# A change to a kernel

A Trainium2 kernel in raw Bass. Each change is traced through the code before it is run; then its result is given, and at the end why.

## The inputs

From the reference program:

~~~python
D_MODEL = 1024
BATCH = 1
SEQ = 256
DEPTH = 2
GRID_W = 64
CTX_LEN = 256
N_MIXERS = 2
N_ATTN_LAYERS = (DEPTH + 1) // 2
N_POOL_LAYERS = DEPTH // 2
N_MOD = 6
N_HEADS = 8
HEAD_DIM = 64
V_DIM = 2 * HEAD_DIM
ROPE_THETA = 10000.0
Q_BLOCK = 128
POOL_WINDOWS = (2, 4, 8, 16)
N_POOL_GROUPS = 4
POOL_GROUP_DIM = D_MODEL // N_POOL_GROUPS
N_EXPERTS = 32
N_EXPERT_GROUPS = 4
EXPERTS_PER_GROUP = N_EXPERTS // N_EXPERT_GROUPS
TOP_K = 2
D_EXPERT = D_MODEL // 2
MOE_BLOCK = 256
NORM_EPS = 1e-6
kernel_name = 'hybrid_diffattn_pool_moe_dit'
_drawn_inputs = setup_inputs
def setup_inputs(seed: int = 0) -> dict:
    key = jax.random.key(seed)
    ks = jax.random.split(key, 26)
    f32 = jnp.float32
    D = D_MODEL
    G = POOL_GROUP_DIM
    def nrm(k, shape, scale):
        return jax.random.normal(k, shape, f32) * scale
    return {
        'x': nrm(ks[0], (BATCH, SEQ, D), 1.0),
        'c': nrm(ks[1], (BATCH, D), 1.0),
        'ctx': nrm(ks[2], (BATCH, CTX_LEN, D), 1.0),
        'c_ctx': nrm(ks[3], (D,), 1.0),
        'ada_w': nrm(ks[4], (DEPTH, D, N_MOD * D), 0.5 * D ** -0.5),
        'ada_b': nrm(ks[5], (DEPTH, N_MOD * D), 0.01),
        'norm1_g': 1.0 + nrm(ks[6], (DEPTH, D), 0.05),
        'norm2_g': 1.0 + nrm(ks[7], (DEPTH, D), 0.05),
        'attn_w_in': nrm(ks[8], (N_ATTN_LAYERS, D, 3 * D), D ** -0.5),
        'attn_w_out': nrm(ks[9], (N_ATTN_LAYERS, N_HEADS * V_DIM, D), (N_HEADS * V_DIM) ** -0.5),
        'attn_q_gain': 1.0 + nrm(ks[10], (N_ATTN_LAYERS, HEAD_DIM), 0.05),
        'attn_k_gain': 1.0 + nrm(ks[11], (N_ATTN_LAYERS, HEAD_DIM), 0.05),
        'attn_lq1': nrm(ks[12], (N_ATTN_LAYERS, HEAD_DIM), 0.1),
        'attn_lk1': nrm(ks[13], (N_ATTN_LAYERS, HEAD_DIM), 0.1),
        'attn_lq2': nrm(ks[14], (N_ATTN_LAYERS, HEAD_DIM), 0.1),
        'attn_lk2': nrm(ks[15], (N_ATTN_LAYERS, HEAD_DIM), 0.1),
        'attn_sub_gain': 1.0 + nrm(ks[16], (N_ATTN_LAYERS, V_DIM), 0.05),
        'pool_w_in': nrm(ks[17], (N_POOL_LAYERS, D, D), D ** -0.5),
        'pool_w_group': nrm(ks[18], (N_POOL_LAYERS, N_POOL_GROUPS, G, G), G ** -0.5),
        'pool_scale': 1.0 + nrm(ks[19], (N_POOL_LAYERS, D), 0.1),
        'pool_w_out': nrm(ks[20], (N_POOL_LAYERS, D, D), D ** -0.5),
        'router_w': nrm(ks[21], (D, N_EXPERTS), D ** -0.5),
        'router_b': nrm(ks[22], (N_EXPERTS,), 0.01),
        'moe_w_gate': nrm(ks[23], (DEPTH, N_EXPERTS, D, D_EXPERT), D ** -0.5),
        'moe_w_up': nrm(ks[24], (DEPTH, N_EXPERTS, D, D_EXPERT), D ** -0.5),
        'moe_w_down': nrm(ks[25], (DEPTH, N_EXPERTS, D_EXPERT, D), D_EXPERT ** -0.5),
    }
def setup_inputs(seed=0):
    import zlib
    import numpy as np
    out = dict(_drawn_inputs(seed))
    spreads = {}
    factors = {'attn_q_gain': 5.665, 'attn_lq2': 8.0, 'router_b': 3.139}
    for name, (base, spread) in spreads.items():
        noise = np.random.default_rng([zlib.crc32(name.encode()), seed]).standard_normal(out[name].shape)
        drawn = base * np.exp(spread * noise) if base else spread * noise
        out[name] = jnp.asarray(drawn.astype(out[name].dtype))
    for name, factor in factors.items():
        out[name] = (out[name] * factor).astype(out[name].dtype)
    return out
~~~

## The kernel

This version passes the check below. Parts that the changes do not touch are left out, as marked.

~~~python
import math
from contextlib import ExitStack
import numpy as np
import concourse.bass as bass
from concourse import mybir
F32 = mybir.dt.float32
# ... lines 7 to 12 stand in the diff
P = 128
D = 1024
KC = D // P
SEQ = 256
NT = SEQ // P
HEADS, HD = 8, 64
EPS = 1e-6
LAM_INIT = 0.8 - 0.6 * math.exp(-0.3 * 0)
SCALE = HD ** -0.5
NE, NG, PER_G = 32, 4, 8
FF = 512
SLOTS = 64
OVER = (2 * SEQ) // (SLOTS + 1)
PAIR = 2 * SLOTS
BODY = 6
TURNS = NE // BODY
HALF = SEQ
WINDOWS = (2, 4, 8, 16)
POOL_ORDER = (6, 7, 4, 5, 2, 3, 0, 1)
PAD = max(WINDOWS) // 2
UP = SEQ + 2 * PAD
# ... lines 34 to 42 stand in the diff
V_C, V_N1, V_N2, V_PS, V_SUB, V_ADA = 0, 16, 32, 48, 56, 57
N_VEC = V_ADA + 64
R_QG, R_KG, R_LQ, R_RB = 0, 64, 128, 384
N_ROW = 416
OUT_SCALE = 1 - LAM_INIT
PE_BLOCKS = (0, 1, 9, 10)
ADA_AT = {1: 9, 3: 10}
UNIT_LOADS = ((0, 2, 9), (1, 3, 10), ("k", 4, 5, 6, 7))
LATE = (8, 11)
TURN = {i: n for n, i in enumerate((0, 1, 2, 3, 4, 5, 6, 7, 9, 10, 8, 11))}
COL_PARTS = (0, 1, 3, 4)
SPREAD_PARTS = (3, 4)
SPREAD_COLS = [V_N2, V_N2 + 8] + [V_ADA + 8 * (4 * l + q) for l in range(2) for q in (2, 3)]
def constants():
    c = np.zeros((P, N_CONST_D), np.float32)
    r = np.arange(P)
    c[:, C_ID:C_ID + P] = np.eye(P)
    c[:, C_TRI:C_TRI + P] = r[:, None] >= r[None, :]
# ... lines 61 to 68 stand in the diff
    inv = (10000.0 ** (-np.arange(0, half, 2, dtype=np.float32) / half)).astype(np.float32)
    t = np.arange(SEQ)
    ar = (t // 64).astype(np.float32)[:, None] * inv
    ac = (t % 64).astype(np.float32)[:, None] * inv
    cos = np.cos(np.concatenate([ar, ar, ac, ac], 1))
    sin = np.sin(np.concatenate([-ar, ar, -ac, ac], 1))
    rope = np.stack([cos, sin]).astype(np.float32).reshape(2, NT, P, HD).transpose(2, 0, 1, 3)
    n = np.stack([np.minimum(t + w // 2, SEQ) - np.maximum(t - w // 2, 0) for w in WINDOWS])
    inv_n = (np.float32(1) / n.astype(np.float32)).astype(np.float32)
    return c, np.ascontiguousarray(rope).reshape(P, -1), inv_n.reshape(1, -1)
def program(nc, x_d, ctx_d, ada_w, ada_b, w_in, w_out, pool_in, pool_grp, pool_out, router_w,
            w_gate, w_up, w_down, vec_d, row_d, const_d, rope_d, inv_n_d, out_d):
    stack = ExitStack()
    with stack:
        def sb(name, n, dt=F32):
            return stack.enter_context(nc.sbuf_tensor(name, [P, n], dt))
        def sem(name):
# ... lines 86 to 97 left out
        const = sb("const", N_CONST)
# ... lines 99 to 105 left out
        PS = stack.enter_context(nc.psum_tensor("PS", [P, 8, 512], F32))
        def bank(i, n=1):
            return PS[:, i, :] if n == 1 else PS[:, i:i + n, :].rearrange("p b n -> p (b n)")
        ident = const[:, C_ID:C_ID + P]
        tri = const[:, C_TRI:C_TRI + P]
        ones = const[:, C_ONES:C_ONES + P]
        count_w = const[:, C_COUNT:C_COUNT + P].bitcast(BF16)
# ... lines 113 to 156 left out
        rbias2 = rope_g[:, 256:288]
        x_cols = [x_sb[:, t, :].rearrange("p (q k) -> p k q", k=KC) for t in range(NT)]
        sg = HT[:, 2048:2304].rearrange("p (t n) -> p t n", t=NT)
        t_sb = HT[:, 2560:3072]
        t_last = KT[:, 0:512]
        silu_sb = HT[:, 3072:3328]
        h_sb = HT[:, 3328:3584]
        h_pairs = h_sb.rearrange("p (b q) -> p q b", b=2)
        picked = PICK[:, :].rearrange("p (t n) -> p t n", t=NT)
        part = [rope_g[:, 256 * a:256 * a + 256].rearrange("p (t n) -> p t n", t=NT) for a in range(2)]
        part_d = rope_g[:, :].rearrange("p (t n) -> p t n", t=NT)
        y_sb = TMP[:, 0:1024]
        route = sb("route", 20)
        pos, gate, pcur, dpos, dpos2 = (route[:, 4 * i:4 * i + 4] for i in range(5))
        first_slot = HT[:, 2304:2304 + NE + 8].bitcast(I32)
        mhalf = sb("mhalf", 16)
        def rt(i, n=64):
            return TMP[:, 64 * i:64 * i + n]
# ... lines 175 to 180 stand in the diff
                                                                      ((11, 0), slot[0][:, 8192:12288]), ((11, 1), slot[0][:, 8192:12288]))}
        pool_w = slot[2][:, 0:8192].rearrange("p (k n) -> p k n", k=KC)
        grp_w = slot[2][:, 8192:10240].rearrange("p (g i n) -> p g i n", g=4, i=2)
        pout_w = slot[0][:, 0:8192].rearrange("p (k n) -> p k n", k=KC)
        dT = KQH[:, 2064:4112].rearrange("p (b t) -> p b t", b=8)
        y1T = HT[:, 2048:4096].rearrange("p (b t) -> p b t", b=8)
        up = QT[:, 16:16 + 2 * UP].rearrange("p (i t) -> p i t", i=2)
        pool_sum = [TMP[:, 1024:1024 + 2 * UP].rearrange("p (i t) -> p i t", i=2),
                    QT[:, 16 + 2 * UP:16 + 4 * UP].rearrange("p (i t) -> p i t", i=2)]
        root_diag = QT[:, 1104:1104 + SEQ]
        root_row = QT[:, 1360:1360 + SEQ]
        shift_u = QT[:, 1616:1616 + KC]
        squares_out = HT[:, 2048:3072]
        inv_n = TMP[:, 0:1024].rearrange("p (g t) -> p g t", g=4)
        ss0, ms0 = stat[:, 0:4], stat[:, 4:8]
        ssn, msn = stat[:, 12:14], stat[:, 14:16]
        ssk, msk = stat[:, 18:34], stat[:, 34:50]
# ... lines 198 to 208 left out
        def gather_bank(half, k):
            b = ((5, 6, 7, 3), (6, 7, 3, 2))[half][k % 4]
            return PS[:, b, 0:HALF]
# ... lines 212 to 223 left out
        unit_in = [[sem(f"unit_in_{u}_{half}") for half in range(2)] for u in range(3)]
        w_in_s = {n: sem(f"w{n}_in") for n in "vqo"}
        chain = sem("chain")
# ... lines 227 to 235 left out
        rt_mm, rt_sb, lg_ready, lg_exp, rt_sel, rt_cnt, routed = (sem(n) for n in ("rt_mm", "rt_sb", "lg_ready", "lg_exp", "rt_sel", "rt_cnt", "routed"))
# ... lines 237 to 244 left out
        end_dn_in = {e: [sem(f"end_dn_in_{e}_{a}") for a in range(2)] for e in (NE - 2, NE - 1)}
        end_first = sem("end_first")
        end_bank = (7, 5)
        class Layer:
            def __init__(self, l):
                self.l = l
                self.gu_in = [sem(f"gu_in{l}_{i}") for i in range(3)]
                self.gu2_in = [sem(f"gu2_in{l}_{i}") for i in range(3)]
                self.gu_half = sem(f"gu_half{l}")
                self.dn_in = [sem(f"dn_in{l}_{i}") for i in range(3)]
                (self.chosen, self.sg_ready, self.xw_ready, self.gu_done, self.silu_done, self.h_ready, self.tr_done, self.t_ready,
                 self.dn_done, self.y_v) = (
                    sem(f"{n}{l}") for n in ("chosen", "sg_ready", "xw_ready", "gu_done", "silu_done", "h_ready", "tr_done", "t_ready",
# ... lines 258 to 265 left out
        def _(sp):
# ... lines 267 to 388 left out
        def _(pool):
# ... lines 390 to 397 left out
            nc.gpsimd.tensor_copy(count_w, const[:, C_TRI:C_TRI + 2 * P]).then_inc(pool_consts, 1)
# ... lines 399 to 430 left out
            for t in range(NT):
                inverse_root(12 + t, msn[:, t:t + 1])
            windows(layers[0])
            for t in range(NT):
                inverse_root(14 + t, msn[:, t:t + 1])
            for t in range(NT):
                inverse_root(16 + t, msn[:, t:t + 1])
            windows(layers[1])
        @block.tensor
        def _(pe):
            mm, tr = nc.tensor.matmul, nc.tensor.transpose
            def ada_mm(i, u):
# ... lines 443 to 446 left out
                for half in range(2):
                    pe.wait_ge(unit_in[u][half], 16 * UNIT_LOADS[u].index(i) + 16)
                    for c in range(2):
                        for j in range(4):
                            k = 2 * j + c
                            ins = mm(PS[32 * j:32 * j + 32, half, :], ccols[:, 32 * k:32 * k + 32],
# ... lines 453 to 474 left out
            def fin_product(i, k):
# ... lines 476 to 478 left out
                elif k % 4 == 3:
                    half = k // 4
                    ins = mm(bank(fin_bank(i) + half), ones, acc[:, 512 * half:512 * half + 512], start=True, stop=True)
# ... lines 482 to 485 left out
            for i in range(6):
                ins = mm(PS[:, 2 + i // 4, P * (i % 4):P * (i % 4) + P], spread_l[:, P * i:P * i + P], ident, start=True, stop=True)
            ins.then_inc(spread_mm, 1)
            def first_blocks(half):
                for i in range(2):
# ... lines 491 to 495 left out
                    for c in range(2):
                        for j in range(4):
                            k = 2 * j + c
                            ins = mm(PS[32 * j:32 * j + 32, i, :], ccols[:, 32 * k:32 * k + 32],
# ... lines 500 to 515 left out
            for _ in range(2):
                mm(bank(7), ident, unit(0)[:, 0, 0:512], start=True, stop=True)
            def first_keys(part):
                pe.wait_ge(unit_in[2][part], 16)
                for n in range(2):
                    for half in range(2):
                        for k in range(4 * part, 4 * part + 4):
                            if n == 0 and half == 0:
                                pe.wait_ge(h_x, KC + k + 1)
                            ins = mm(bank(4 + 2 * n + half), hT[:, k, P * n:P * n + P],
# ... lines 526 to 540 left out
            def proj(n):
# ... lines 542 to 546 left out
                for half in range(2):
                    for k in range(KC):
                        if n == 2 and half == 0:
                            pe.wait_ge(h_c, k + 1)
                        ins = mm(bank(4 + 2 * (n % 2) + half), hT[:, k, P * t:P * t + P],
# ... lines 552 to 565 left out
            def scores(u):
# ... lines 567 to 573 left out
                for m in range(2):
                    half = slice(HD * m, HD * m + HD)
                    ins = mm(bank(score_bank(u) + m), qT[half, h, P * qt:P * qt + P], kT[half, h, :], start=True, stop=True)
                ins.then_inc(scored, 1)
            def router_bias(L, b):
                pe.wait_ge(rw_in, 16 * (L.l + 1))
                for k in range(KC):
                    ins = mm(PS[:, b, 0:32], col(L.l, 3)[:, k:k + 1].broadcast_to([P, P]), rw[:, k, :], start=k == 0, stop=k == KC - 1)
# ... lines 582 to 601 left out
            def values_product(u):
# ... lines 603 to 606 left out
                for c in range(4):
                    ins = mm(PS[:, 3, 0:128], wT[:, u % 2, c, :], vals[:, c, P * h:P * h + P], start=c == 0, stop=c == 3)
                ins.then_inc(pv_done, 1)
            def project_outputs(q):
                for h in range(HEADS):
                    ins = mm(bank(4 + q), oT[:, h, P * (q // 2):P * (q // 2) + P],
# ... lines 613 to 653 left out
            def stay_busy(count, b):
                for _ in range(count):
                    mm(bank(b), ones, const[:, 0:512], start=True, stop=True)
# ... lines 657 to 670 left out
                        if k % 4 == 3:
                            ins.then_inc(xr_tr, 1)
            def route_products(L):
                pe.wait_ge(rw_ready, L.l + 1)
                pe.wait_ge(xr_v, L.l + 1)
                pe.wait_ge(xr_a, 3 * L.l + 3)
                for c in range(2):
                    for j in range(4):
                        ins = mm(PS[32 * j:32 * j + 32, 0, 0:256], rw[:, 2 * j + c, :], h2T[:, 2 * j + c, :],
                                 start=c == 0, stop=c == 1)
                ins.then_inc(rt_mm, 1)
                pe.wait_ge(rt_sb, L.l + 1)
                for t in range(NT):
                    ins = mm(PS[:, 1, 32 * t:32 * t + 32], part_lg[:, P * t:P * t + P],
                             const[:, C_STACK:C_STACK + 32], start=True, stop=True)
                ins.then_inc(rt_mm, 1)
# ... lines 687 to 699 stand in the diff
                for b in range(4):
                    ins = mm(bank(b), z[:, 0:128], z[:, :], start=not last, stop=last, skip_group_check=True)
                return ins
            def gather_high(half, k, t):
                part = xhi[:, t, P * k:P * k + P]
                mm(gather_bank(half, k), part, picked[:, t, :], start=t == 0, stop=False)
            def gather_low(half, k, t):
                part = xlo[:, t, P * k:P * k + P]
                return mm(gather_bank(half, k), part, picked[:, t, :], start=False, stop=t == NT - 1)
            def gate_up(s, xs, ks):
                for k in ks:
                    for f in range(2):
                        ins = mm(PS[64 * f:64 * f + 64, 4, :], xs[:, k, 0:SLOTS],
                                 gu_w[s][:, :, k, 256 * f:256 * f + 256], start=k == 0, stop=k == KC - 1)
                return ins
            def transposes(s2):
# ... lines 716 to 721 left out
            def down(s, turned=t_sb, b=6):
                for c in range(4):
                    a, j = divmod(c, 2)
                    lhs = turned[:, 256 + P * j + 64 * a:256 + P * j + 64 * a + 64]
                    for f in range(2):
                        ins = mm(PS[64 * f:64 * f + 64, b, :], lhs, dn_w[s][:, c, 512 * f:512 * f + 512],
                                 start=c == 0, stop=c == 3)
                return ins
            def down_half(s, a, turned, b):
                for c in (2 * a, 2 * a + 1):
                    lhs = turned[:, 256 + P * (c - 2 * a) + 64 * a:256 + P * (c - 2 * a) + 64 * a + 64]
                    for f in range(2):
                        ins = mm(PS[64 * f:64 * f + 64, b, :], lhs, dn_w[s][:, c, 512 * f:512 * f + 512],
                                 start=c == 0, stop=c == 3)
                return ins
            def end_down(s, a, f):
                for c in (2 * a, 2 * a + 1):
                    lhs = t_last[:, 256 + P * (c - 2 * a) + 64 * a:256 + P * (c - 2 * a) + 64 * a + 64]
                    for h in range(2):
                        n = 512 * f + 256 * h
                        ins = mm(PS[64 * h:64 * h + 64, end_bank[f], 0:256], lhs, dn_w[s][:, c, n:n + 256],
                                 start=c == 0, stop=c == 3)
                return ins
            def combine(L, y, f, done=None):
                pe.wait_ge(L.y_v, y + f + 1)
                for t in range(NT):
                    ins = mm(bank(2 * t + f), (t_sb if done is None else t_last)[:, P * t:P * t + P], y_sb[:, 512 * f:512 * f + 512], start=False,
                             stop=done is not None, skip_group_check=True)
# ... lines 750 to 780 left out
            def combine_overflow():
                for t in range(NT):
                    for f in range(2):
                        mm(bank(2 * t + f), t_sb[:, P * t:P * t + P], y_sb[:, 512 * f:512 * f + 512], start=False, stop=False,
                           skip_group_check=True)
# ... lines 786 to 890 left out
            for n, b in enumerate(POOL_ORDER):
# ... lines 892 to 895 left out
                for k in range(KC):
                    if n == 0:
                        pe.wait_ge((h2_v, h2_a)[k % 2], k // 2 + 1)
                    ins = mm(PS[:, n % 4, 0:SEQ + 1], pool_w[:, k, P * b:P * b + P], xa[:, k, :],
                             start=k == 0, stop=k == KC - 1)
                ins.then_inc(u_done, 1)
                if n == 0:
                    for t in range(NT):
                        pe.wait_ge(root_ready, t + 1)
                        ins = mm(PS[:, 4, P * t:P * t + P], ones, root_diag[:, P * t:P * t + P], start=True, stop=True)
# ... lines 906 to 909 left out
            for n, q in enumerate(POOL_ORDER):
# ... lines 911 to 914 left out
                for i in range(2):
                    ins = mm(PS[:, 4 + n % 4, 0:256], grp_w[:, g, i, P * ob:P * ob + P], dT[:, 2 * g + i, :],
# ... lines 917 to 920 left out
            for q in range(4):
                for n, k in enumerate(POOL_ORDER):
                    if q == 0:
                        pe.wait_ge(y1_ready, n + 1)
                    ins = mm(bank(q), y1T[:, k, P * (q // 2):P * (q // 2) + P],
# ... lines 926 to 931 left out
        def _(act):
            A = nc.scalar.activation
# ... lines 934 to 937 left out
            A(ccols[:, :].rearrange("p (k m) -> p m k", m=32)[:, 0:2, :],
              vec[:, V_C:V_C + 16].rearrange("p (m k) -> p m k", m=2), ACT.Silu).then_inc(silu_c, 1)
            act.wait_ge(x_in, 16)
            for t in range(NT):
                if t:
                    act.wait_ge(ss_ready, t)
                A(sq, x_sb[:, t, :], ACT.Square, accum_out=ss0[:, t:t + 1]).then_inc(ss_ready, 1)
# ... lines 945 to 953 left out
            act.dma_start(const[:, P:N_CONST], const_d[:, P:N_CONST]).then_inc(table_in, 16)
            act.wait_ge(ctx_in, 16)
            for t in range(NT):
                act.wait_ge(ss_ready, 2 + t)
                A(sq, ctx_sb[:, t, :], ACT.Square, accum_out=ss0[:, 2 + t:3 + t]).then_inc(ss_ready, 1)
# ... lines 959 to 967 left out
            for k in range(KC):
                act.wait_ge(xt, KC + k + 1)
                A(hT[:, k, 256:512], PS[:, 2 + k % 2, 0:256], ACT.Identity, bias=col(2, 1)[:, k:k + 1],
                  scale=col(2, 0)[:, k:k + 1]).then_inc(h_c, 1)
            A(lam_s, lam_s, ACT.Exp).then_inc(lam_exp, 1)
# ... lines 973 to 982 left out
            def exponentials(u):
# ... lines 984 to 987 left out
                for m in range(2):
                    ins = A(probs[:, b, m, :], bank(score_bank(u) + m), ACT.Exp, bias=ust(b, 2 + m),
                            accum_out=ust(b, 4 + m))
                ins.then_inc(exp_done, 1)
            def outputs(g):
                act.wait_ge(o_tr, g + 1)
                A(oT[:, 4 * (g % 2):4 * (g % 2) + 4, P * (g // 2):P * (g // 2) + P],
# ... lines 995 to 1018 left out
            def output_copy(u):
# ... lines 1020 to 1024 left out
                A(o_sb[:, u % 8, :], PS[:, 3, 0:128], ACT.Identity, scale=inv_z(u, 0)).then_inc(o_ready, 1)
                if u >= 1:
                    act.wait_ge(o_ready, 2 * u)
                A(PS[:, 3, 128:256], PS[:, 3, 0:128], ACT.Square, scale=inv_z(u, 0),
# ... lines 1029 to 1046 left out
            def square_tokens(n, t):
# ... lines 1048 to 1050 left out
                A(squares_out if n == 1 else bank(2 * t, 2), x_sb[:, t, :], ACT.Square, accum_out=ssn[:, t:t + 1]).then_inc(ssn_ready, 1)
            def norm_part():
                for k in range(1, KC, 2):
                    act.wait_ge(nt_tr, k + 1)
                    A(xa[:, k, 0:SEQ], PS[:, 4 + k % 4, 0:256], ACT.Identity, scale=col(1, 0)[:, k:k + 1]).then_inc(h2_a, 1)
                for t in range(NT):
                    square_tokens(1, t)
                act.wait_ge(ssn_ready, 4)
            def route_part(L):
                n = 2 * L.l
                def high_parts(t):
                    act.wait_ge(pow_done, 13 + 4 * L.l + t)
                    A(xhi[:, t, :].rearrange("p (k q) -> p k q", k=KC), x_cols[t], ACT.Identity, scale=msn[:, t:t + 1]).then_inc(xn_ready, 1)
                square_tokens(n, 0)
                high_parts(0)
                for b in range(3):
                    t, q = divmod(b, 2)
                    act.wait_ge(xr_tr, 4 * L.l + b + 1)
                    nc.scalar.copy(h2T[:, 4 * q:4 * q + 4, P * t:P * t + P], PS[:, 4 + b, :].rearrange("p (k n) -> p k n", k=4)).then_inc(xr_a, 1)
                square_tokens(n, 1)
# ... lines 1071 to 1077 stand in the diff
                A(dense[:, k, HALF * half:HALF * half + HALF], gather_bank(half, k), ACT.Identity,
                  bias=col(L.l, 3)[:, k:k + 1], scale=col(L.l, 2)[:, k:k + 1]).then_inc(xs_a, 1)
            def experts(L):
                for k in range(4):
                    spread(L, 0, k)
                act.wait_ge(L.gu_done, 1)
                A(silu_sb, PS[:, 4, 0:256], ACT.Silu).then_inc(L.silu_done, 1)
                spread(L, 1, 1)
                spread(L, 1, 3)
                act.wait_ge(L.tr_done, 1)
                nc.scalar.copy(t_sb[:, 256:512], PS[:, 5, 256:512]).then_inc(L.t_ready, 1)
                for k in range(5, KC, 2):
                    spread(L, 1, k)
                def step(e, c, last=False, first=False):
                    if not first:
                        act.wait_ge(L.tr_done, e + 1)
                        a = 256 * (1 - c % 2)
# ... lines 1095 to 1097 left out
                    if not last:
                        act.wait_ge(L.gu_done, e + 2)
                        act.wait_ge(L.h_ready, e + 1)
                        A(silu_sb, PS[:, 4, 0:256], ACT.Silu).then_inc(L.silu_done, 1)
                step(0, 0, first=True)
# ... lines 1103 to 1107 left out
                with act.If(n_ov > 0):
                    with act.Fori(0, OVER) as i:
                        with act.If(i < n_ov):
                            act.wait_ge(L.ov_pe, 2 * i + 1)
                            A(silu_sb, PS[:, 4, 0:256], ACT.Silu).then_inc(L.ov_act, 1)
# ... lines 1113 to 1120 left out
            for n, b in enumerate(POOL_ORDER):
                act.wait_ge(up_raw, n + 1)
                u = up[:, n % 2, PAD:PAD + SEQ]
                A(u, u, ACT.Identity, bias=shift_u[:, n:n + 1]).then_inc(up_ready, 1)
            for n, q in enumerate(POOL_ORDER):
                act.wait_ge(y1_done, n + 1)
                A(y1T[:, q, :], PS[:, 4 + n % 4, 0:256], ACT.Identity, scale=vec[:, V_PS + q:V_PS + q + 1]).then_inc(y1_ready, 1)
# ... lines 1128 to 1135 left out
        def _(dve):
            V = nc.vector
            linked = [0]
            def link(ins):
                linked[0] += 1
                ins.then_inc(chain, 1)
                dve.wait_ge(chain, linked[0])
            V.memset(ccols[:, :], 0.0).then_inc(zeroed, 1)
            dve.wait_ge(vec_in, 16)
            for i, c in enumerate(SPREAD_COLS):
                ins = V.tensor_copy(spread_l[:, P * i:P * i + P].rearrange("p (a b) -> p a b", b=16),
                                    vec[:, c:c + 8].unsqueeze(2).broadcast_to([P, KC, 16]))
# ... lines 1148 to 1159 left out
            def mod_use(i):
# ... lines 1161 to 1174 left out
                if i in PE_BLOCKS:
                    for m in range(who):
                        ins = V.reduce_sum(nt_tmp[:, 8 * m:8 * m + 8], parts[:, :, :, m], AX)
                    link(ins)
                else:
                    link(V.reduce_sum(nt_tmp[:, 0:8], bank(0, 2).rearrange("p (k n) -> p k n", k=KC), AX))
                q = COL_PARTS.index(p)
                for m in range(who):
                    to = col(2 if m else l, (1, 0, 3, 2)[q])
                    s = nt_tmp[:, 8 * m:8 * m + 8]
                    if q % 2 == 0:
                        ins = V.tensor_tensor(to, s, bias_col(i), ALU.add)
                    else:
                        ins = V.tensor_tensor(nt_tmp[:, 16 + 8 * m:24 + 8 * m], s, bias_col(i), ALU.add)
                if q % 2:
                    link(ins)
                    v0 = (V_N1 if q == 1 else V_N2) + 8 * l
                    for m in range(who):
                        to = col(2 if m else l, (1, 0, 3, 2)[q])
                        ins = V.scalar_tensor_tensor(to, nt_tmp[:, 16 + 8 * m:24 + 8 * m], 1.0, vec[:, v0:v0 + 8], ALU.add, ALU.mult)
# ... lines 1195 to 1233 left out
            def first_use(half):
                dve.wait_ge(mod_fin, half + 1)
                ks = slice(4 * half, 4 * half + 4)
                for i in range(2):
                    parts = bank(i).rearrange("p (k j m) -> p k j m", k=4, j=4)
                    for m in range(2):
                        ins = V.reduce_sum(nt_tmp[:, 8 * i + 4 * m:8 * i + 4 * m + 4], parts[:, :, :, m], AX)
# ... lines 1241 to 1257 left out
            for i in range(6):
                ins = V.tensor_tensor(spread_t[:, i], PS[:, 2 + i // 4, P * (i % 4):P * (i % 4) + P].rearrange("p (b k) -> p b k", b=16),
                                      diag.unsqueeze(2).broadcast_to([P, 16, KC]), ALU.mult)
            ins.then_inc(spread_used, 1)
            dve.wait_ge(spread_used, 1)
            for i, c in enumerate(SPREAD_COLS):
                V.reduce_sum(vec[:, c:c + 8], spread_t[:, i].rearrange("p b k -> p k b"), AX)
# ... lines 1265 to 1268 left out
            for a, r in ((0, R_QG), (2, R_KG)):
                g = rows[:, r:r + HD]
                V.tensor_tensor(tab[:, a], rope_raw[:, 0], g.unsqueeze(1).broadcast_to([P, NT, HD]), ALU.mult)
                gh = g.rearrange("p (q h n) -> p q h n", q=2, h=2)
                for t in range(NT):
                    to = tab[:, a + 1, t].rearrange("p (q h n) -> p q h n", q=2, h=2)
                    of = rope_raw[:, 1, t].rearrange("p (q h n) -> p q h n", q=2, h=2)
                    for h in range(2):
                        V.tensor_tensor(to[:, :, h], of[:, :, h], gh[:, :, 1 - h], ALU.mult)
# ... lines 1278 to 1281 left out
            V.reduce_sum(lam_s, lt, AX)
# ... lines 1283 to 1285 left out
            link(V.scalar_tensor_tensor(neglam, lam_s[:, 1:2], -LAM_INIT, lam_s[:, 0:1], ALU.add, ALU.subtract))
            def kq_item(m):
# ... lines 1288 to 1292 left out
                link(V.reduce_sum(ssk, sq.rearrange("p (h d) -> p h d", d=HD), AX))
                V.tensor_scalar(msk, ssk, 1.0 / HD, EPS, ALU.mult, ALU.add).then_inc(ms_ready, 1)
                if turned:
# ... lines 1296 to 1299 left out
                    V.tensor_tensor(ra.rearrange("p (h d) -> p h d", d=HD), raw.rearrange("p (h d) -> p h d", d=HD),
                                    tab[:, a, t].unsqueeze(1).broadcast_to([P, 16, HD]), ALU.mult)
                    for s in range(2):
                        ins = V.tensor_tensor(b4[:, :, :, s], r4[:, :, :, 1 - s],
                                              sn[:, :, s].unsqueeze(1).broadcast_to([P, 16, 2, 16]), ALU.mult)
                    link(ins)
                    link(V.tensor_tensor(ra, ra, rb, ALU.add))
                else:
                    link(V.tensor_tensor(ra.rearrange("p (h d) -> p h d", d=HD), raw.rearrange("p (h d) -> p h d", d=HD),
                                         rows[:, R_KG:R_KG + HD].unsqueeze(1).broadcast_to([P, 16, HD]), ALU.mult))
# ... lines 1310 to 1312 left out
                V.tensor_tensor(qn.rearrange("p (h d) -> p h d", d=HD), ra.rearrange("p (h d) -> p h d", d=HD),
                                msk.unsqueeze(2).broadcast_to([P, 16, HD]), ALU.mult).then_inc(qn_ready, 1)
# ... lines 1315 to 1326 left out
            def maxima(u):
# ... lines 1328 to 1331 left out
                V.tensor_reduce(ust(b, 2, 2), PS[:, score_bank(u):score_bank(u) + 2, :], AX, ALU.max, negate=True).then_inc(max_ready, 1)
# ... lines 1333 to 1350 left out
            def router_columns(L, b):
                dve.wait_ge(rb_mm, L.l + 1)
                V.tensor_tensor(rbias2, PS[:, b, 0:32], rbias[:, :], ALU.add)
                V.tensor_tensor(rw, rw, col(L.l, 2).unsqueeze(2).broadcast_to([P, KC, NE]), ALU.mult).then_inc(rw_ready, 1)
# ... lines 1355 to 1358 left out
            def normalise(g):
                dve.wait_ge(pow_done, 8 + g + 1)
                o = o_sb[:, 4 * (g % 2):4 * (g % 2) + 4, :]
                V.tensor_tensor(o, o, oms[:, 4 * g:4 * g + 4].unsqueeze(2).broadcast_to([P, 4, P]), ALU.mult).then_inc(on_ready, 1)
# ... lines 1363 to 1389 left out
            def residual(g, first, wait):
                for q in range(4):
# ... lines 1392 to 1395 left out
                    link(V.tensor_tensor(res_t, bank(first + q), gate_row[g][:, half], ALU.mult))
# ... lines 1397 to 1400 left out
            def mean_square(n, t):
                dve.wait_ge(ssn_ready, 2 * n + t + 1)
                V.tensor_scalar(msn[:, t:t + 1], ssn[:, t:t + 1], 1.0 / D, EPS, ALU.mult, ALU.add).then_inc(ms_ready, 1)
            def low_parts(L, t, half):
                dve.wait_ge(xn_ready, 2 * L.l + t + 1)
                chunks, columns = slice(4 * half, 4 * half + 4), slice(512 * half, 512 * half + 512)
                V.scalar_tensor_tensor(xlo[:, t, columns].rearrange("p (k q) -> p k q", k=4), x_cols[t][:, chunks, :], msn[:, t:t + 1],
                                       xhi[:, t, columns].rearrange("p (k q) -> p k q", k=4), ALU.mult, ALU.subtract).then_inc(lo_ready, 1)
            def norm_part():
# ... lines 1410 to 1414 left out
                for t in range(NT):
                    dve.wait_ge(pow_done, 15 + t)
                    V.tensor_scalar(root_diag[:, P * t:P * t + P], ident, msn[:, t:t + 1], None, ALU.mult).then_inc(root_ready, 1)
            def scaled_inputs(n):
                dve.wait_ge(u_done, n + 1)
                if n == 0:
                    dve.wait_ge(root_mm, 1)
                    link(V.tensor_copy(root_row, PS[:, 4, 0:SEQ]))
                V.tensor_tensor(up[:, n % 2, PAD:PAD + SEQ], PS[:, n % 4, 0:SEQ], root_row, ALU.mult)
                V.tensor_copy(shift_u[:, n:n + 1], PS[:, n % 4, SEQ:SEQ + 1]).then_inc(up_raw, 1)
            def norm_sums(L):
                n = 2 * L.l
                dve.wait_ge(xr_tr, 4 * L.l + 4)
                V.tensor_copy(h2T[:, 4:8, P:2 * P], PS[:, 7, :].rearrange("p (k n) -> p k n", k=4)).then_inc(xr_v, 1)
                mean_square(n, 1)
                low_parts(L, 0, 0)
            def across(ap, n=NE):
                return ap.unsqueeze(2).broadcast_to([P, NT, n])
# ... lines 1433 to 1515 stand in the diff
                oh1, oh2, t = t2(rt(3)), t2(rt(4)), t2(rt(2))
                ov, cum, before = rt(11, 32), rt(11, 64)[:, 32:64], rt(12, 32)
                ranks = t2(rt(1))
                V.scalar_tensor_tensor(t, row(C_IOTA, NE), float(SLOTS), ranks, ALU.mult, ALU.add)
                V.tensor_scalar(pd, ranks, SLOTS - 0.5, None, ALU.is_ge)
                link(V.tensor_scalar(ov, cnt, SLOTS + 0.5, None, ALU.is_ge))
                for n in range(2, SEQ // SLOTS):
                    link(V.scalar_tensor_tensor(ov, cnt, SLOTS * n + 0.5, ov, ALU.is_ge, ALU.add))
                link(V.tensor_tensor_scan(cum, const[:, C_ONES:C_ONES + 32], ov, 0.0, ALU.mult, ALU.add))
                link(V.tensor_tensor(before, cum, ov, ALU.subtract))
                link(V.scalar_tensor_tensor(late, before, float(SLOTS), const[:, C_DELTA:C_DELTA + NE], ALU.mult, ALU.add))
                link(V.tensor_tensor(pd, pd, late.unsqueeze(1).broadcast_to([P, NT, NE]), ALU.mult))
                link(V.tensor_tensor(pd, pd, t, ALU.add))
                for oh in (oh1, oh2):
                    ins = V.tensor_tensor(oh, pd, oh, ALU.mult)
                link(ins)
                link(V.reduce_sum(pos, rt(3, 128).rearrange("p (a e) -> p a e", e=NE), AX))
                link(V.tensor_copy(pcur, pos))
            def overflow_tiles(L):
                ov, cum, before, tile_e = rt(5, 32), rt(11, 64)[:, 32:64], rt(12, 32), rt(7, 8)
                cmp = rt(0, 7 * 32).rearrange("p (i e) -> p i e", i=OVER)
                cmp2 = rt(8, 7 * 32).rearrange("p (i e) -> p i e", i=OVER)
                tile_s = rt(7, 24)[:, 8:16]
                wide = [P, OVER, NE]
                def tiles(c):
                    return const[:, c:c + OVER].unsqueeze(2).broadcast_to(wide)
                link(V.scalar_tensor_tensor(ov, before, -float(SLOTS), dstart, ALU.mult, ALU.add))
                V.tensor_tensor(cmp2, before.unsqueeze(1).broadcast_to(wide), tiles(C_IOTA), ALU.is_le)
                link(V.tensor_tensor(cmp, cum.unsqueeze(1).broadcast_to(wide), tiles(C_IOTA), ALU.is_le))
                link(V.reduce_sum(tile_e[:, 0:OVER], cmp, AX))
            def overflow_slots(L):
                ov, cum, before, tile_e = rt(5, 32), rt(11, 64)[:, 32:64], rt(12, 32), rt(7, 8)
                cmp = rt(0, 7 * 32).rearrange("p (i e) -> p i e", i=OVER)
                cmp2 = rt(8, 7 * 32).rearrange("p (i e) -> p i e", i=OVER)
                tile_s = rt(7, 24)[:, 8:16]
                wide = [P, OVER, NE]
                link(V.tensor_tensor(cmp2, cmp2, cmp, ALU.subtract))
                link(V.tensor_tensor(cmp2, cmp2, ov.unsqueeze(1).broadcast_to(wide), ALU.mult))
                link(V.reduce_sum(tile_s[:, 0:OVER], cmp2, AX))
                link(V.scalar_tensor_tensor(tile_s[:, 0:OVER], const[:, C_IOTA:C_IOTA + OVER], float(SLOTS), tile_s[:, 0:OVER], ALU.mult, ALU.add))
# ... lines 1556 to 1560 left out
            def choose(n, g, done, count, ready):
                for a in range(2):
                    for t in range(NT):
                        i = 2 * a + t
                        ins = V.tensor_scalar(part[a][:, t, 0:n], const[:, C_IOTA:C_IOTA + n], pcur[:, i:i + 1],
                                              gate[:, i:i + 1], ALU.is_equal, ALU.mult)
# ... lines 1567 to 1569 left out
            def spread_v(L, half, k):
                dve.wait_ge(xg_done, 16 * L.l + KC * half + k + 1)
                V.tensor_scalar(dense[:, k, HALF * half:HALF * half + HALF], gather_bank(half, k),
# ... lines 1573 to 1584 left out
            def experts(L):
                pick(L, dpos)
# ... lines 1587 to 1589 left out
                link(V.tensor_scalar(dpos2, dpos, -float(HALF), None, ALU.add))
# ... lines 1591 to 1605 left out
                choose(PAIR, sg, L.chosen, 1, L.sg_ready)
# ... lines 1607 to 1611 left out
                def step(e, c, it):
                    if c % 2:
                        V.tensor_scalar(pcur, pcur, -float(PAIR), None, ALU.add).then_inc(L.chosen, 1)
                        g = 3 * it + c // 2
                        dve.wait_ge(L.chosen, 2 * g + 2)
                        dve.wait_ge(L.tr_done, e + 1)
                        choose(PAIR, sg, L.chosen, 2 * g + 3, L.sg_ready)
# ... lines 1619 to 1669 left out
            for turn in range(4):
# ... lines 1671 to 1685 left out
                link(V.tensor_tensor(mean, cur[:, :, PAD:PAD + SEQ], inv_n[:, g].unsqueeze(1).broadcast_to([P, 2, SEQ]), ALU.mult))
                V.tensor_tensor(dT[:, 2 * g:2 * g + 2, :], mean, up[:, :, PAD:PAD + SEQ], ALU.subtract).then_inc(d_ready, 1)
# ... lines 1688 to 1698 left out
def kernel(**inputs):
    import concourse.bacc as bacc
    from concourse.bass_utils import run_bass_kernel_spmd
    a = {n: np.ascontiguousarray(v) for n, v in inputs.items()}
# ... lines 1703 to 1705 left out
    vec = np.concatenate([columns(a["c"]), columns(a["c_ctx"]), columns(a["norm1_g"]), columns(a["norm2_g"]),
                          columns(a["pool_scale"]), a["attn_sub_gain"].reshape(P, 1), columns(ada_cols)], 1)
    row = np.concatenate([a[n].reshape(-1) for n in ("attn_q_gain", "attn_k_gain", "attn_lq1", "attn_lk1", "attn_lq2",
                                                     "attn_lk2", "router_b")])[None]
    const, rope, inv_n = constants()
    arrays = {n: a[n] for n in _DIRECT}
    arrays |= {"vec": np.ascontiguousarray(vec), "row": np.ascontiguousarray(row), "const": const, "rope": rope, "inv_n": inv_n}
# ... lines 1713 to 1718 left out
~~~

## The check

Each version is built for the chip and then run in the instruction-level simulator with its race detector on. The run must end, and the outputs must be finite and agree with the reference within bounds. A version can fail by a data race, a semaphore race, a deadlock, NaN or inf, wrong values, a read of memory that it has not written, or a refusal by the build. The simulator fills memory that was never written with NaN and refuses most reads of bytes that still belong to an earlier tile. The race detector takes semaphore waits and drains, with what follows from them, as order. Queue order serves between TensorE's matmuls and transposes, except in the row-tile case below; on another engine it does not order a compute instruction's write after an earlier compute instruction's read, whatever the distance. It also counts as data races, when nothing orders them, two engines on one PSUM bank and 32-partition quadrant, reads included; two matmuls from different row tiles of one tiling mode into one bank and quadrant; and two Pool instructions in which different Q7 cores both read or both write the same 16 partitions, the cores being counted from each operand's start partition. A wait on an engine's compute instruction covers its earlier compute instructions. Most reads of SBUF or PSUM bytes last written under another tensor's name are refused, padding included.

## Change 1, to the kernel above

~~~diff
--- before.py
+++ after.py
@@ -7,6 +7,7 @@
 BF16 = mybir.dt.bfloat16
 F32R = mybir.dt.float32r
 I32 = mybir.dt.int32
+U32 = mybir.dt.uint32
 ALU = mybir.AluOpType
 ACT = mybir.ActivationFunctionType
 AX = mybir.AxisListType.X
@@ -34,9 +35,7 @@
 C_ID, C_TRI, C_ONES, C_COUNT = 0, 128, 256, 384
 C_IOTA = 512
 C_STACK = C_IOTA + HALF
-C_W4 = C_STACK + 32
-C_W32 = C_W4 + 4
-C_DELTA = C_W32 + 32
+C_DELTA = C_STACK + 32
 N_CONST = C_DELTA + 32
 C_DIAG = N_CONST
 N_CONST_D = C_DIAG + 16
@@ -61,8 +60,6 @@
     c[:, C_ONES:C_ONES + P] = 1
     c[:, C_IOTA:C_IOTA + HALF] = np.arange(HALF)
     c[:, C_STACK:C_STACK + 32] = r[:, None] % 32 == np.arange(32)
-    c[:, C_W4:C_W4 + 4] = NG - np.arange(4)
-    c[:, C_W32:C_W32 + 32] = NE - np.arange(32)
     c[:, C_DELTA:C_DELTA + 32] = NE * SLOTS - SLOTS - SLOTS * np.arange(32)
     c[:, C_DIAG:C_DIAG + 16] = r[:, None] % 16 == np.arange(16)
     half = HD // 2
@@ -175,6 +172,10 @@
         def t2(ap):
             return ap.rearrange("p (t e) -> p t e", t=NT)
         chosen = t2(rt(8, 32).bitcast(BF16))
+        running = t2(rt(8)[:, 32:64].bitcast(BF16))
+        top_exp = rt(9, 16)
+        top_p = top_exp.rearrange("p (t g a) -> p t g a", t=NT, a=2)
+        g_sel = rt(10, 8).rearrange("p (t g) -> p t g", t=NT)
         tri_b, ones_b = count_w[:, 0:P], count_w[:, P:2 * P]
         acc_of |= {8: QT[:, 512:1536], 11: TMP[:, 1024:2048]}
         late_w = {n: ap.rearrange("p (k n) -> p k n", k=4) for n, ap in (((8, 0), slot[1][:, 0:4096]), ((8, 1), KT),
@@ -687,13 +688,17 @@
                 stay_busy(5, 7)
                 pe.wait_ge(lg_ready, L.l + 1)
                 ada_fin(LATE[L.l])
-                pe.wait_ge(rt_sel, L.l + 1)
+                pe.wait_ge(rt_sel, 2 * L.l + 1)
                 pe.wait_ge(pool_consts, 2)
-                mm(PS[:, 3, 0:32], ones_b, chosen[:, 0, :], start=True, stop=False)
-                mm(PS[:, 3, 0:32], ones_b, chosen[:, 1, :], start=False, stop=True).then_inc(rt_cnt, 1)
-                mm(PS[:, 2, 0:32], ones_b, chosen[:, 1, :], start=True, stop=False)
-                mm(PS[:, 2, 0:32], tri_b, chosen[:, 0, :], start=False, stop=True)
-                mm(PS[:, 2, 32:64], tri_b, chosen[:, 1, :], start=True, stop=True).then_inc(rt_cnt, 1)
+                for t in range(NT):
+                    mm(PS[:, 2, 64:96], ones_b, chosen[:, t, :], start=t == 0, stop=t == 1)
+                mm(PS[:, 2, 0:64], tri_b, chosen.rearrange("p t e -> p (t e)"), start=True, stop=False, skip_group_check=True)
+                mm(PS[:, 2, 0:32], ones_b, chosen[:, 1, :], start=False, stop=False, skip_group_check=True)
+                pe.wait_ge(rt_sel, 2 * L.l + 2)
+                for t in range(NT):
+                    for u in range(NT):
+                        ins = mm(PS[:, 2, 32 * u:32 * u + 32], ones_b, running[:, t, :], start=False, stop=t == 1, skip_group_check=True)
+                ins.then_inc(rt_cnt, 1)
                 stay_busy(2, 7)
             def add_zero(last):
                 z = ccols[:, :].bitcast(BF16)
@@ -1071,7 +1076,7 @@
                 act.wait_ge(rt_mm, 2 * L.l + 1)
                 nc.scalar.copy(part_lg, PS[:, 0, 0:256]).then_inc(rt_sb, 1)
                 act.wait_ge(lg_ready, L.l + 1)
-                A(rt(0), rt(0), ACT.Exp).then_inc(lg_exp, 1)
+                A(top_exp, top_exp, ACT.Exp).then_inc(lg_exp, 1)
                 high_parts(1)
             def spread(L, half, k):
                 act.wait_ge(xg_done, 16 * L.l + KC * half + k + 1)
@@ -1433,83 +1438,83 @@
             def row(c, n, m=NT):
                 return const[:, c:c + n].unsqueeze(1).broadcast_to([P, m, n])
             def routing(L):
-                pr, pm, t, oh1, oh2, srt = (t2(rt(i)) for i in range(6))
-                td = t2(rt(9))
-                sm = rt(10, 64)
-                mx, _, tm, v1, v2 = (sm[:, 2 * i:2 * i + 2] for i in range(5))
-                gs, gt = sm[:, 16:24].rearrange("p (t g) -> p t g", t=NT), sm[:, 24:32].rearrange("p (t g) -> p t g", t=NT)
-                gsel = sm[:, 32:40].rearrange("p (t g) -> p t g", t=NT)
-                cnt = rt(6)[:, 0:32]
-                dcum, dsel_all, dsel = rt(15, 32), rt(13, 128), (t2(rt(13)), t2(rt(14)))
+                pr, srt = t2(rt(0)), t2(rt(5))
+                first = rt(1).bitcast(U32)
+                both = rt(2)
+                groups = "p (q s) -> p q s"
+                mx, sums, order, found = (rt(i, n) for i, n in ((11, 2), (12, 16), (6, 16), (6, 32)))
+                found = found[:, 16:32].bitcast(U32)
                 dve.wait_ge(rt_mm, 2 * L.l + 2)
                 lg = PS[:, 1, 0:64].rearrange("p (t e) -> p t e", t=NT)
                 dve.wait_ge(pow_done, 14 + 4 * L.l)
                 dve.wait_ge(rw_ready, L.l + 1)
                 for tt in range(NT):
-                    ins = V.scalar_tensor_tensor(pr[:, tt], lg[:, tt], msn[:, tt:tt + 1], rbias2, ALU.mult, ALU.add)
-                link(ins)
-                link(V.reduce_max(mx, pr, AX))
-                V.tensor_tensor(pr, pr, across(mx), ALU.subtract).then_inc(lg_ready, 1)
-                dve.wait_ge(lg_exp, L.l + 1)
-                for tt in range(NT):
-                    for g in range(NG):
-                        ins = V.max(srt[:, tt, 8 * g:8 * g + 8], pr[:, tt, 8 * g:8 * g + 8])
+                    V.scalar_tensor_tensor(pr[:, tt], lg[:, tt], msn[:, tt:tt + 1], rbias2, ALU.mult, ALU.add)
+                link(V.memset(sums, -1.0))
+                for q in range(NT * NG):
+                    ins = V.max(rt(5)[:, 8 * q:8 * q + 8], rt(0)[:, 8 * q:8 * q + 8])
                 link(ins)
                 s4 = srt.rearrange("p t (g s) -> p t g s", g=NG)
-                link(V.tensor_tensor(gs, s4[:, :, :, 0], s4[:, :, :, 1], ALU.add))
-                link(V.reduce_max(mx, gs, AX))
+                link(V.reduce_max(mx, s4[:, :, :, 0], AX))
+                V.tensor_tensor(top_p, s4[:, :, :, 0:2], mx.unsqueeze(2).unsqueeze(3).broadcast_to([P, NT, NG, 2]),
+                                ALU.subtract).then_inc(lg_ready, 1)
+                for q in range(NT * NG):
+                    ins = V.max_index(first[:, 8 * q:8 * q + 8], rt(5)[:, 8 * q:8 * q + 8], rt(0)[:, 8 * q:8 * q + 8])
+                link(ins)
+                one = rt(13, 128).rearrange("p (a q s) -> p a q s", a=2, s=PER_G)
+                for a in range(2):
+                    ins = V.tensor_tensor(one[:, a], const[:, C_IOTA:C_IOTA + PER_G].unsqueeze(1).broadcast_to([P, NT * NG, PER_G]),
+                                          first.rearrange(groups, s=8)[:, :, a].unsqueeze(2).broadcast_to([P, NT * NG, PER_G]), ALU.is_equal)
+                link(ins)
+                link(V.tensor_tensor(both, rt(13), rt(14), ALU.add))
+                dve.wait_ge(lg_exp, L.l + 1)
+                s8 = sums.rearrange("p (t g) -> p t g", t=NT)
+                link(V.tensor_tensor(s8[:, :, 0:NG], top_p[:, :, :, 0], top_p[:, :, :, 1], ALU.add))
                 for tt in range(NT):
-                    ins = V.scalar_tensor_tensor(gt[:, tt], gs[:, tt], mx[:, tt:tt + 1], const[:, C_W4:C_W4 + NG], ALU.is_equal, ALU.mult)
+                    ins = V.max(order[:, 8 * tt:8 * tt + 8], s8[:, tt])
                 link(ins)
-                link(V.reduce_max(tm, gt, AX))
-                link(V.tensor_tensor(gsel, gt, across(tm, NG), ALU.is_equal))
-                def g8(ap, tt):
-                    return ap[:, tt].unsqueeze(2).broadcast_to([P, NG, PER_G])
-                def e4(ap, tt):
-                    return ap[:, tt].rearrange("p (g s) -> p g s", g=NG)
                 for tt in range(NT):
-                    ins = V.tensor_tensor(e4(pm, tt), e4(pr, tt), g8(gsel, tt), ALU.mult)
+                    ins = V.max_index(found[:, 8 * tt:8 * tt + 8], order[:, 8 * tt:8 * tt + 8], s8[:, tt])
                 link(ins)
-                def first_largest(v, oh):
-                    link(V.reduce_max(v, pm, AX))
-                    for tt in range(NT):
-                        ins = V.scalar_tensor_tensor(t[:, tt], pm[:, tt], v[:, tt:tt + 1], const[:, C_W32:C_W32 + NE], ALU.is_equal, ALU.mult)
-                    link(ins)
-                    link(V.reduce_max(tm, t, AX))
-                    link(V.tensor_tensor(oh, t, across(tm), ALU.is_equal))
-                first_largest(v1, oh1)
-                link(V.scalar_tensor_tensor(pm, oh1, -4.0, pm, ALU.mult, ALU.add))
-                first_largest(v2, oh2)
-                V.tensor_tensor(chosen, oh1, oh2, ALU.add).then_inc(rt_sel, 1)
-                dve.wait_ge(rt_cnt, 2 * L.l + 1)
-                V.tensor_tensor_scan(dcum, const[:, C_ONES:C_ONES + 32], PS[:, 3, 0:32], 0.0, ALU.mult, ALU.add)
-                link(V.tensor_copy(cnt, PS[:, 3, 0:32]))
-                dve.wait_ge(rt_cnt, 2 * L.l + 2)
-                behind = PS[:, 2, 0:64].rearrange("p (t e) -> p t e", t=NT)
-                link(V.tensor_tensor(td, dcum.unsqueeze(1).broadcast_to([P, NT, NE]), behind, ALU.subtract))
-                for oh, to in ((oh1, dsel[0]), (oh2, dsel[1])):
-                    ins = V.tensor_tensor(to, td, oh, ALU.mult)
+                link(V.tensor_tensor(g_sel, const[:, C_IOTA:C_IOTA + NG].unsqueeze(1).broadcast_to([P, NT, NG]),
+                                     found.rearrange("p (t n) -> p t n", t=NT)[:, :, 0:1].broadcast_to([P, NT, NG]), ALU.is_equal))
+                in_group = rt(10, 8).unsqueeze(2).broadcast_to([P, NT * NG, PER_G])
+                ins = V.scalar_tensor_tensor(rt(8, 32).bitcast(BF16).rearrange(groups, s=PER_G), both.rearrange(groups, s=PER_G), -1.0, in_group,
+                                             ALU.mult, ALU.mult)
+                ins.then_inc(rt_sel, 1)
+                dve.wait_ge(rt_sel, 2 * L.l + 1)
+                V.tensor_tensor_scan(running.rearrange("p t e -> p (t e)"), const[:, C_ONES:C_ONES + 64], chosen.rearrange("p t e -> p (t e)"),
+                                     -1.0, ALU.mult, ALU.subtract).then_inc(rt_sel, 1)
+                for a in range(2):
+                    ins = V.tensor_tensor(rt(3 + a).rearrange(groups, s=PER_G), one[:, a], in_group, ALU.mult)
                 link(ins)
-                link(V.reduce_sum(dpos, dsel_all.rearrange("p (a e) -> p a e", e=NE), AX))
+                dve.wait_ge(rt_cnt, L.l + 1)
+                to = rt(13, 128).rearrange("p (a n) -> p a n", a=2)
+                link(V.tensor_tensor(to, PS[:, 2, 0:64].unsqueeze(1).broadcast_to([P, 2, 64]), rt(3, 128).rearrange("p (a n) -> p a n", a=2),
+                                     ALU.mult))
+                link(V.reduce_sum(dpos, rt(13, 128).rearrange("p (a e) -> p a e", e=NE), AX))
             def gates():
-                v1, v2, v12 = (rt(10)[:, 2 * i:2 * i + 2] for i in range(3, 6))
-                link(V.tensor_tensor(v12, v1, v2, ALU.add))
+                vt, v12 = rt(11, 16), rt(12, 2)
+                v = rt(12, 6)[:, 2:6].rearrange("p (a t) -> p a t", a=2)
+                vg = vt.rearrange("p (t g a) -> p t g a", t=NT, a=2)
+                link(V.tensor_tensor(vg, top_p, g_sel.unsqueeze(3).broadcast_to([P, NT, NG, 2]), ALU.mult))
+                link(V.reduce_sum(v.rearrange("p a t -> p t a"), vg.rearrange("p t g a -> p t a g"), AX))
+                link(V.tensor_tensor(v12, v[:, 0], v[:, 1], ALU.add))
                 link(V.reciprocal(v12, v12))
-                V.tensor_tensor(gate[:, 0:2], v1, v12, ALU.mult)
-                link(V.tensor_tensor(gate[:, 2:4], v2, v12, ALU.mult))
+                link(V.tensor_tensor(gate[:, :].rearrange("p (a t) -> p a t", a=2), v, v12.unsqueeze(1).broadcast_to([P, 2, NT]), ALU.mult))
             dstart = rt(15)[:, 32:64]
             def pick(L, at):
                 for t in range(NT):
-                    ins = V.tensor_scalar(part_d[:, t, :], const[:, C_IOTA:C_IOTA + HALF], at[:, t:t + 1], None, ALU.is_equal)
-                link(ins)
-                for t in range(NT):
+                    link(V.tensor_scalar(part_d[:, t, :], const[:, C_IOTA:C_IOTA + HALF], at[:, t:t + 1], None, ALU.is_equal))
                     V.scalar_tensor_tensor(picked[:, t, :], const[:, C_IOTA:C_IOTA + HALF], at[:, 2 + t:3 + t], part_d[:, t, :],
                                            ALU.is_equal, ALU.add).then_inc(picked_in, 1)
             def first_places(L):
                 cnt, ranks, dcum = rt(6)[:, 0:32], t2(rt(1)), rt(15, 32)
-                behind = PS[:, 2, 0:64].rearrange("p (t e) -> p t e", t=NT)
-                V.tensor_tensor(ranks, cnt.unsqueeze(1).broadcast_to([P, NT, NE]), behind, ALU.subtract)
+                place = PS[:, 2, 0:64].rearrange("p (t e) -> p t e", t=NT)
+                link(V.tensor_scalar(cnt, PS[:, 2, 64:96], -1.0, None, ALU.mult))
+                link(V.tensor_tensor_scan(dcum, const[:, C_ONES:C_ONES + 32], cnt, 0.0, ALU.mult, ALU.add))
                 link(V.tensor_tensor(dstart, dcum, cnt, ALU.subtract))
+                V.tensor_tensor(ranks, place, dstart.unsqueeze(1).broadcast_to([P, NT, NE]), ALU.subtract)
                 V.tensor_copy(first_slot[:, 0:NE], dstart).then_inc(slots_known, 1)
             def positions(L):
                 pd, late, tile_e, cnt = t2(rt(9)), rt(12, 64)[:, 32:64], rt(7, 8), rt(6)[:, 0:32]
~~~

### Trace

1. Hunks in order.
 - `U32` is added. `C_W4` and `C_W32` go, and `C_DELTA = C_STACK + 32`; the host columns follow.
 - New views: `running` (rt(8) columns 32:64), `top_exp` rt(9,16), `g_sel` rt(10,8).
 - PE: the counts move from bank 3 to bank 2 columns 64:96, and places accumulate in bank 2 columns 0:64. `rt_sel` is waited at 2L+1 and 2L+2; `rt_cnt` rises once per layer.
 - ACT: Exp runs on `top_exp` instead of rt(0).
 - DVE: `routing`, `gates`, `pick` and `first_places` are rewritten.

2. Constants. `C_DELTA` = 512+256+32 = 800, `N_CONST` = 832, `C_DIAG` = 832, `N_CONST_D` = 848. The printed uses of `C_W4` and `C_W32` were all in `routing` and are gone. `const[:, C_IOTA:C_IOTA + 256]` ends at 768. ACT loads `const[:, P:N_CONST]`, which follows by name.

3. Sizes. `rt(8)` is 64 fp32. `rt(8,32).bitcast(BF16)` gives 64 bf16, t2 gives [P,2,32]. `rt(8)[:, 32:64]` gives another 64 bf16, so `running` does not overlap `chosen`. rt(9,16) splits as t 2, g 4, a 2 = 16. `found` first spans rt(6) columns 0:32, then 16:32 as U32; `order` is 0:16. `sums` is rt(12) 0:16 and `mx` is rt(11) 0:2. All are disjoint.

4. Logits and maxima. Two ops write rt(0), then `link(V.memset(sums, -1.0))`. The link waits on the memset, and a wait on an instruction covers earlier ones, so rt(0) is ordered. Eight `V.max` on 8 elements each follow; block q = 4t+g. `link(ins)` follows. `s4[..., 0]` is [P,2,4], and reduce over X gives [P,2]. This is the max over all experts of the token. Closed.

5. `top_p` is s4[..., 0:2] minus mx as [P,2,4,2], written to rt(9). Does ACT Exp in place race with DVE? DVE next reads rt(5) and rt(0) and writes rt(1), rt(13..14), rt(2), all outside rt(9). It reads `top_p` only after `lg_exp >= L.l + 1`. ACT waits on `lg_ready`. An earlier reader of rt(9) is `positions` (`pd`) in layer 0, on DVE, chained since. Closed.

6. Write after read on DVE itself. `mx` at rt(11) is read by the `top_p` op, and next written in `gates` (`vt`) after many links. `first` at rt(1) is written after rt(1)'s earlier readers in the previous layer. rt(13,128) `one` is written by two ops on disjoint halves. The `both` op reads rt(13) and rt(14): `one[:, a]` with q 8, s 8 = 64 each, so they match. Closed.

7. `max_index` needs 8 values in and 8 indices, here in uint32. `rt(1).bitcast(U32)` has 64 entries. Are the first two indices right on equal values? Ties between fp32 logits are practically absent. The `is_equal` reads fp32 iota against uint32 indices; the Vector engine converts integer streams to fp32, exact for small values. The first comparison concerns `first[..., a]` broadcast over s; shape [P,8,8]. Closed.

8. Group choice. `s8` is [P,2,8]; positions 4:8 of each token keep -1.0. Sums are exponentials with total at least 0, and one is at least 1, so pads never win. `sums` is a slice of 16 rearranged to 2×8; `s8[:, :, 0:NG]` is written [P,2,4]. `V.max` on `s8[:, tt]` gives eight sorted. The eight include four values of -1; `max_index` on those duplicates yields some index, but only index 0 of `found` is used: `[:, :, 0:1]`. Closed. Could two groups' sums underflow to equal zeros? The top one is at least 1, unaffected.

9. Selection within the group. The old code masked to the chosen group and took its two largest; the new takes the group's sorted top two. Same. The exponentials are monotone, so ordering by logits agrees. The gate is v/(v1+v2): the second could underflow to tiny but finite, and the sum is at least the leading term. The best group contains large enough exponentials since its sum is the maximum, at least 1. Closed.

10. `chosen` = both × -1 × in_group, so -1 at the chosen. The layout q = 4t+g, s matches expert 8g+s. `rt(10, 8).unsqueeze(2).broadcast_to([P, NT * NG, PER_G])` is [P,8,8]. -1 is exact in bf16. Scan for `running`: state = 1·state - chosen, starting at -1: op0 mult (ones × state), op1 subtract (minus data1). The ones operand needs 64 columns of `C_ONES` (256:384): 64 fit. The inclusive scan over 64 entries gives -1 + count so far. But the scan runs through t: `running` flattened is tokens of t=0 then of t=1 for the same partition.

11. What does the scan need to yield? The old place was dcum[e] - behind[e]; behind is tri over chosen, r >= column. With lhsT = tri, out[m] = Σ_k tri[k,m] chosen[k], k >= m: tokens at or after m. So behind(t=0) = later tokens of tile 0 including itself, plus all of tile 1. Position = cumulative inclusive count - behind. The new PE sum for slot (u,e): tri gives -behind, plus ones·chosen[1] for u=0. Then it adds Σ_t ones_b·`running[:, t, :]` into each of the two u ranges. Needed total: dcum[e].

12. Does Σ over k, t of running equal dcum? running[k,0,e] = -1 + Σ_{e'≤e} c0. running[k,1,e] = -1 + 2 (tile 0's two picks) + Σ_{e'≤e} c1, each token choosing two. Their sum is Σc0 + Σc1 + (-1 + 1) = prefix counts. Summed over k this is exactly dcum[e]. Values range -1..3, exact in bf16. Closed: the -1 start cancels the +2.

13. The scan's sign: -1.0 is passed as the initial value, then mult, then subtract, as in `tensor_tensor_scan(cum, ..., ov, 0.0, ALU.mult, ALU.add)`. Output bf16 while the state stays fp32; even a bf16 state is exact.

14. PE flags, bank 2. The first product with `start` at 64:96 clears the bank's bits, then the second accumulates. Next `start=True` at 0:64 clears bits of the bank, data at 64:96 stays. The following `start=False` products land on 0:32 and 32:64 where bits are set, so they add. No later product goes to 64:96. Simulator groups: 0:64 opened with `skip_group_check=True`; the first 64:96 group had stopped. Closed. `stop=t == 1` at u=0, then u=1 at t=0 stop False: order is t outer, so the last of each has stop True.

15. Semaphores. `rt_sel` increments 2 per layer: PE waits 1,2 then 3,4. DVE waits 2L+1 before the scan: it reads chosen. PE's wait of 2L+2 comes from the same engine's later op. `rt_cnt` is once, waited at L+1. `chosen` product on PE reads rt(8) columns 0:32, which the DVE scan only reads; the scan writes columns 32:64. Any other `rt_cnt` waiter lies in omitted lines.

16. PSUM sharing. DVE reads bank 2 only after `rt_cnt`. `stay_busy(2, 7)` uses bank 7. Who next writes bank 2? `gather_bank` half 1 uses bank 2, and `add_zero` writes banks 0..3, formerly also against `first_places` reading bank 2. Now `cnt` is also read there from bank 2, at the start of the same function, before `ranks`. Does the release still cover it? The `ranks` read is followed by `tensor_copy ... then_inc(slots_known, 1)`, whose increment comes later than both. `ada_fin` bank use is omitted; it precedes the new bank-2 products on PE and formerly did too.

17. `dpos`. `one × in_group` goes to rt(3), rt(4), reading rt(13..14). Then `to` writes rt(13,128) after `link(ins)`, operand PSUM [P,2,64] broadcast. reduce gives four values, (a,t) order, as `dpos` index 2a+t expects; `at[:, t]` and `at[:, 2 + t]` match. rt(3)/rt(4) later serve as oh1, oh2 in `positions`. Old oh stayed there likewise. Closed.

18. The scan reads `chosen`, and `rt(3 + a)` writes do not touch rt(8). `V.max_index` of rt(5) and rt(0) are complete before overflow. rt(0) is reused by `cmp`, after links.

19. `gates`: `vt` rt(11,16), `v12` rt(12)[0:2], `v` rt(12)[2:6]. `rt(12, 6)[:, 2:6]` a=2,t=2. reduce of vg "p t a g" gives [P,2,2], output v as "p t a". vg sums over g with one nonzero. Gate index 2a+t matches. The two-dim slice `gate[:, :]` is 4 wide. When is `gates` called relative to `positions`, which writes `pd` at rt(9) over `top_p`, `ov` at rt(11), `before` at rt(12)? The call is in left-out lines (1587-1605). The old `gates` read rt(10) only, which survives `positions`. `overflow_tiles` uses cmp2 = rt(8, 224), rt(8)–rt(11), so it would also have clobbered old v1, v2 at rt(10). `positions` alone would be the difference. Lines 1587-1589 come between `pick` and `dpos2`; the place of `gates` is not printed and nothing shows it after `positions`.

20. `first_places`: `cnt` = -(-counts) at rt(6), positive. The scan on rt(15,32) is linked after it; `dstart` sits at rt(15)[32:64]. `ranks` = place - dstart: place = dcum - behind, minus dcum - cnt, gives cnt - behind, the old value. rt(1) held `first`, dead by then. `dstart` is read by `ranks` after a link. `tensor_copy(first_slot, dstart)` likewise. Before this function, does anything need `cnt`, once written in `routing`? Printed readers are `positions` and this one.

21. `pick`: the loop now links each `part_d[:, t]` and then reads it. t=1's `part_d[:, 1]` differs from t=0's region, so no overwrite. `part_d` is rope_g 0:512 and overlaps `rbias2` at 256:288; the last `rbias2` read is in the first loop of `routing`, long linked. `link` for t=1 does not disturb `picked_in`: 2 per layer as before.

22. Operand legality. `max_index` and `max` take SBUF fp32, outputs 8 wide. `V.tensor_scalar(cnt, PS[:, 2, 64:96], ...)` has one PSUM input. The scan output to bf16 SBUF and `scalar_tensor_tensor` to bf16 are ordinary; bf16 `chosen` was written before too. Matmul moving N=64 bf16 with `tri_b` matches types. The rearrange of `chosen` "p t e -> p (t e)" is contiguous.

23. Weighing. The riskiest new accesses are the shared accumulation in bank 2, closed by the start order in step 14, and the signed scan, closed by the cancellation in step 12. The remaining doubt is the unseen place of `gates` and a builder rule on low-precision scan output. The forecast is a pass.

Verdict before the run: it passes the check (chance of passing: 77 in 100).

### Result

The version passed the check.

## Why change 1 passed

A near version failed with a data race:

~~~text
PsumBankConflict: PSUM bank conflict (core 0): DVE READ(PS) and the earlier PE WRITE(PS) both use PSUM bank 2, partitions 0-31, and nothing orders them: the earlier instruction is PE instruction #639 and engine DVE is only synchronized with PE instructions through #637.
Prior Instruction I-1638 :  PE Matmult out=[dt.float32@PS_set+1120:[[4096, 128], [1, 32]]] in=[dt.bfloat16@TMP_set+1120:[[4096, 128], [1, 32]], dt.bfloat16@const_set+896:[[1664, 128], [1, 128]]] start_tensor_calc=False stop_tensor_calc=True tile_size=(128, 128) tile_position=(0, 0)  update:S[rt_cnt]++1
[cut]
~~~

From that version to this one (the hunks that bear on the fault; one other is left out):

~~~diff
--- before.py
+++ after.py
@@ -699,7 +699,4 @@
                     for u in range(NT):
                         ins = mm(PS[:, 2, 32 * u:32 * u + 32], ones_b, running[:, t, :], start=False, stop=t == 1, skip_group_check=True)
-                ins.then_inc(rt_cnt, 1)
-                for t in range(NT):
-                    ins = mm(PS[:, 2, 96:128], ones_b, running[:, t, :], start=t == 0, stop=t == 1)
                 ins.then_inc(rt_cnt, 1)
                 stay_busy(2, 7)
@@ -1492,5 +1489,5 @@
                     ins = V.tensor_tensor(rt(3 + a).rearrange(groups, s=PER_G), one[:, a], in_group, ALU.mult)
                 link(ins)
-                dve.wait_ge(rt_cnt, 2 * L.l + 1)
+                dve.wait_ge(rt_cnt, L.l + 1)
                 to = rt(13, 128).rearrange("p (a n) -> p a n", a=2)
                 link(V.tensor_tensor(to, PS[:, 2, 0:64].unsqueeze(1).broadcast_to([P, 2, 64]), rt(3, 128).rearrange("p (a n) -> p a n", a=2),
@@ -1513,9 +1510,9 @@
                                            ALU.is_equal, ALU.add).then_inc(picked_in, 1)
             def first_places(L):
-                cnt, ranks = rt(6)[:, 0:32], t2(rt(1))
-                dve.wait_ge(rt_cnt, 2 * L.l + 2)
+                cnt, ranks, dcum = rt(6)[:, 0:32], t2(rt(1)), rt(15, 32)
                 place = PS[:, 2, 0:64].rearrange("p (t e) -> p t e", t=NT)
                 link(V.tensor_scalar(cnt, PS[:, 2, 64:96], -1.0, None, ALU.mult))
-                link(V.tensor_tensor(dstart, PS[:, 2, 96:128], cnt, ALU.subtract))
+                link(V.tensor_tensor_scan(dcum, const[:, C_ONES:C_ONES + 32], cnt, 0.0, ALU.mult, ALU.add))
+                link(V.tensor_tensor(dstart, dcum, cnt, ALU.subtract))
                 V.tensor_tensor(ranks, place, dstart.unsqueeze(1).broadcast_to([P, NT, NE]), ALU.subtract)
                 V.tensor_copy(first_slot[:, 0:NE], dstart).then_inc(slots_known, 1)
~~~

The bank-2 handoff could break most easily. PE forms counts in `PS[:, 2, 64:96]` and places in `PS[:, 2, 0:64]`, then DVE reads both. In this version the last bank-2 product of that sequence carries the only `ins.then_inc(rt_cnt, 1)`. What follows it, `stay_busy(2, 7)`, writes bank 7. DVE reads after `dve.wait_ge(rt_cnt, L.l + 1)`, and a wait on an instruction covers the earlier ones.

The near version put its first increment before two more products into `PS[:, 2, 96:128]`, while DVE waited only for `2 * L.l + 1`. The message names the write: `PS_set+1120` is 1024 + 96, so bank 2, column 96, and `stop_tensor_calc=True` with `TMP_set+1120` is the t=1 `running` product. It is #639. DVE was synchronized only through #637, the first increment's product. The reader is likely the `to` product over `PS[:, 2, 0:64]`; the cut message does not name it. Disjoint columns do not help: the checker's stated rule, and the Trainium skill's PSUM page, go by bank and quadrant.

This version drops those products and obtains `dcum` with `tensor_tensor_scan` over `cnt` on DVE. The near version on a chip is not run; the PSUM page measured such TensorE-write and VectorE-read pairs as `PSUM_COLLISION`.

The trace in hindsight. The forecast was right. Step 16 carries the deciding fact, "DVE reads bank 2 only after `rt_cnt`", with `stay_busy` in bank 7; step 15 adds that it rises once per layer. Neither states that the increment sits on the last bank-2 product, the point on which the near version failed. Steps 12 and 14 recount correctly: the sum over both tiles is the prefix count, and the start order keeps 64:96. One count in step 21 is unsupported: `picked_in` rises by 2 per call of `pick`, not shown to be 2 per layer, and `dpos2` points to a second call in the left-out lines; the change leaves the count as it was. Step 16's later release through `slots_known`, step 19's place of `gates` and step 6's claim that `mx` is next written there rest on left-out lines. Step 7's absence of ties and step 13's fp32 scan state are guesses. The pass settles, for the simulator, the doubts about `gates` and the scan's bf16 output.

To carry over. When PE results for several DVE reads share one PSUM bank, check that DVE's wait covers the last product into that bank and quadrant that does not wait for those reads (an increment on it or on a later product does this), not merely the last product of the columns read.
